# A change to a kernel

A Trainium2 kernel in raw Bass. Each change is traced through the code before it is run; then its result is given, and at the end why.

## The inputs

From the reference program:

~~~python
D_MODEL = 1024
BATCH = 1
SEQ = 512
DEPTH = 1
GRID_W = 64
CTX_LEN = 256
N_MIXERS = 4
EPS = 1e-6
N_MOD = 6
FNET_GROUPS = 4
FNET_GROUP_DIM = D_MODEL // FNET_GROUPS
NA_HEADS = 16
NA_HEAD_DIM = D_MODEL // NA_HEADS
NA_WIN_ROWS = 8
NA_WIN_COLS = 16
SG_CHUNK = 128
SG_GROUPS = 4
SG_DIM = D_MODEL
SG_GROUP_DIM = SG_DIM // SG_GROUPS
ATT_HEADS = 16
ATT_KV_HEADS = 4
ATT_GROUP = ATT_HEADS // ATT_KV_HEADS
ATT_HEAD_DIM = D_MODEL // ATT_HEADS
ATT_Q_BLOCK = 128
ROPE_THETA = 10000.0
FFN_DIM = 2816
FFN_CONV = 3
MIX_WIDTH = D_MODEL
RWKV_WIDTH = MIX_WIDTH // 2
POOL_WIDTH = MIX_WIDTH - RWKV_WIDTH
HEAD_SIZE = 64
N_HEADS = RWKV_WIDTH // HEAD_SIZE
D_DECAY_LORA = max(32, int(round(1.8 * RWKV_WIDTH ** 0.5 / 32)) * 32)
D_AAA_LORA = max(32, int(round(1.8 * RWKV_WIDTH ** 0.5 / 32)) * 32)
D_GATE_LORA = max(32, int(round(0.6 * RWKV_WIDTH ** 0.8 / 32)) * 32)
POOL_WINDOWS = (2, 4, 8, 16)
N_POOL_GROUPS = len(POOL_WINDOWS)
RWKV_COLS = sum(SPLIT_SIZES[:6])
def setup_inputs(seed=0):
    out = dict(first_inputs(seed))
    for name, value in second_inputs(seed + 1).items():
        if name != "x":
            out[name + "_2"] = value
    return out
def setup_inputs(seed=0):
    import zlib
    import numpy as np
    out = dict(_drawn_inputs(seed))
    spreads = {}
    factors = {'b_mod': 4.217,
     'g_norm_mix': 8.0,
     'g_norm_ffn': 7.515,
     'b_ffn_conv': 38.191,
     'w_lora_up_2': 7.835,
     'a0_2': 4.908,
     'ln_b_2': 8.0,
     'k_k_2': 3.08}
    for name, (base, spread) in spreads.items():
        noise = np.random.default_rng([zlib.crc32(name.encode()), seed]).standard_normal(out[name].shape)
        drawn = base * np.exp(spread * noise) if base else spread * noise
        out[name] = jnp.asarray(drawn.astype(out[name].dtype))
    for name, factor in factors.items():
        out[name] = (out[name] * factor).astype(out[name].dtype)
    return out
~~~

## The kernel

This version passes the check below. Parts that the changes do not touch are left out, as marked.

~~~python
from contextlib import ExitStack
import numpy as np
import concourse.bass as bass
from concourse import mybir
P = 128
T = 512
D = 1024
KT = D // P
F = 2816
FT = F // P
TT_ = T // P
FG = 256
NCOS = T // 2 + 2
NSIN = T // 2
NF = NCOS + NSIN
RW = 512
HS = 64
PAIRS = RW // P
CH = 64
NCH = T // CH
NCP = NCH // 2
EPS = 1e-6
GN_EPS = 64e-5
L2_EPS = 1e-12
KAPPA = float(np.exp(-0.5))
# ... lines 26 to 32 stand in the diff
U_UP0 = U_FNET + KT
U_DN0 = U_UP0 + 2 * FT
U_UP1 = U_DN0 + FT
U_DN1 = U_UP1 + 2 * FT
U_IN = U_DN1 + FT
U_OUT = U_IN + len(IN_STARTS)
U_UP2 = U_OUT + KT
U_DN2 = U_UP2 + 2 * FT
# ... lines 41 to 44 left out
Y_ORDER = sorted([("y_out", m + 1, m) for m in range(KT - Y_POOL)] + [("y_out_pool", m + 1, KT - Y_POOL + m) for m in range(Y_POOL)],
                 key=lambda y: y[1] * (9 if y[0] == "y_out_pool" else 5))
# ... lines 47 to 55 left out
NCONST = 3 * P + len(WINDOWS) * PADW
NMASK = 4 * P + len(LEVELS) * P + P
INVERT = range(2, len(LEVELS) + 1)
LAST = len(LEVELS)
# ... lines 60 to 65 stand in the diff
        if i < 2 * KT:
            n = i % 7
        elif i < 5 * KT:
# ... lines 69 to 75 left out
        last[n] = i
# ... lines 77 to 79 left out
        self.bank, self.MB, self.MK, self.TT, self.T = bank, MB, MK, TT, T
        self.U, self.X, self.AA, self.BT, self.KT, self.VT = U, X, AA, BT, KT, VT
        self.MT, self.GH, self.S, self.RP, self.y, self.ysq, self.OV, self.sd = MT, GH, S, RP, y, ysq, OV, sd
# ... lines 83 to 111 left out
def build(nc, a_vec, a_const, a_mask, a_x, a_xt, a_cs, a_wmod, a_w, a_lora, a_pool, out):
# ... lines 113 to 115 left out
    MUL, ADD, SUB, MAX = ALU.mult, ALU.add, ALU.subtract, ALU.max
    with ExitStack() as ctx:
# ... lines 118 to 123 left out
        def view(name, shape, offset, dt=f32):
            return nc.alloc_sbuf_tensor_at(name, shape, dt, offset=offset)
        def fresh(name, shape, dt=f32):
            return view(name, shape, reserve(int(np.prod(shape[1:]))), dt)
# ... lines 128 to 137 left out
        hid_hi = view("hid_hi", [P, FT * T], o_hid, f32r)
        hid_lo = view("hid_lo", [P, FT * T], o_hid + 4 * FT * T, f32r)
        o_misc = reserve(3 * D)
        o_acc = reserve(D)
        o_sums = reserve(2 * T)
        sumsq = view("sumsq", [P, T], o_sums)
        o_rstd = o_sums + 4 * T
        rstd = view("rstd", [P, T], o_rstd)
# ... lines 146 to 148 left out
        small = fresh("small", [P, 64])
        assert place[0] <= nc.sbuf_usable_end, (place[0], nc.sbuf_usable_end)
        ident, ones, bones = const[:, 0:P], const[:, P:2 * P], const[:, 2 * P:3 * P]
        inv_count = const[:, 3 * P:]
        c_silu, gain, sh_dc = small[:, 0:8], small[:, 8:16], small[:, 16:24]
        x_ss, gain2, one_minus_ka, g_both = small[:, 24:28], small[:, 28:36], small[:, 36:40], small[:, 40:48]
        y_dc, g_mid2 = small[:, 48:56], small[:, 56:64]
        def v(name, i=0, n=1):
            return vec[:, VEC[name] + i:VEC[name] + i + n]
# ... lines 158 to 169 left out
        mid_sq = view("mid_sq", [P, T], o_hid + 4 * KT * T)
# ... lines 171 to 183 left out
        o_tb = o_misc + 4 * 4 * T
        def tiles(name, first, n=1):
            return view(name, [P, n, T], o_hid + 4 * T * first)
        rAR = view("rAR", [P, 2, PAIRS, T], o_hid)
        rA, rR = rAR[:, 0, :, :], rAR[:, 1, :, :]
# ... lines 189 to 204 stand in the diff
            def w(name, shape):
                return view(f"{name}{n}", shape, places[name])
# ... lines 207 to 223 left out
        ps = ctx.enter_context(nc.psum_tensor("ps", [P, 8, T], f32))
        sems = {}
        def sem(name):
            if name not in sems:
                sems[name] = ctx.enter_context(nc.semaphore(name))
            return sems[name]
# ... lines 230 to 239 left out
        unit_used = sem("unit_used")
# ... lines 241 to 243 left out
        def step_waits(eng, p):
            def on(sems_, steps):
# ... lines 246 to 252 stand in the diff
        @block.sync
        def _(sp):
            sp.dma_start(vec[:, :], a_vec).then_inc(sem("loaded_vec"), 16)
            for t in range(TT_):
                sp.dma_start(x_tok[:, t, :], a_x[t * P:(t + 1) * P, :]).then_inc(sem(f"loaded_x{t}"), 16)
            sp.dma_start(cs_raw[:, :, :], a_cs).then_inc(sem("loaded_cs"), 16)
            sp.dma_start(const[:, :], a_const).then_inc(sem("loaded_const"), 16)
            def load_unit(u):
                if u >= RING:
                    sp.wait_ge(lo_done, u - RING + 1)
                sp.dma_start(raw[:, u % RING, :], a_w[u]).then_inc(raw_full[u % RING], 16)
# ... lines 264 to 302 left out
            sp.wait_ge(sem("chan_mm"), KT)
# ... lines 304 to 311 left out
            sp.wait_ge(sem("mod_mm"), 6)
            sp.dma_start(lora[:, :, :], a_lora[:, 0:2, :]).then_inc(sem("loaded_lora"), 16)
            sp.dma_start(g_lora[:, :], a_lora[:, 2, :]).then_inc(sem("loaded_lora"), 16)
# ... lines 315 to 321 stand in the diff
            for ready, n, m in Y_ORDER:
                sp.wait_ge(sem(ready), n)
                sp.dma_start(out[m * P:(m + 1) * P, :], act_out[:, m, :]).then_inc(sem("stored"), 16)
            sp.wait_ge(sem("stored"), 16 * KT)
        @block.gpsimd
        def _(pool):
            def low(u, slot):
                pool.wait_ge(hi_done, u + 1)
                nc.gpsimd.tensor_tensor(w_lo[:, slot, :], raw[:, slot, :], w_hi[:, slot, :].bitcast(f32), SUB).then_inc(lo_done, 1)
# ... lines 331 to 344 left out
            def sum_squares(stage):
                s = ffn_sems(stage)
                for m in range(1, KT):
                    pool.wait_ge(s["nx_sq"], m + 1)
                    if m > 1:
                        pool.wait_ge(s["nx_sum"], m - 1)
                    nc.gpsimd.tensor_tensor(sumsq[:, :], sq_buf[:, 0, :] if m == 1 else sumsq[:, :], sq_buf[:, m, :], ADD).then_inc(s["nx_sum"], 1)
# ... lines 352 to 355 left out
            low_through(U_IN + AHEAD - 1, U_OUT)
            u_next = U_OUT
            def pooling(g, win):
                def step(ins):
                    n_chain[0] += 1
# ... lines 361 to 367 stand in the diff
                while k < win:
                    dst = pool_b if src is not pool_b else pool_c
                    step(nc.gpsimd.tensor_tensor(dst[:, PADW:], src[:, PADW:], src[:, PADW - k:PADW + T - k], ADD))
                    src, k = dst, 2 * k
                inv = inv_count[:, g * PADW:(g + 1) * PADW]
                step(nc.gpsimd.tensor_tensor(src[:, PADW:2 * PADW], src[:, PADW:2 * PADW], inv, MUL))
                step(nc.gpsimd.tensor_tensor(src[:, 2 * PADW:], src[:, 2 * PADW:], inv[:, PADW - 1:PADW].to_broadcast([P, T - PADW]), MUL))
# ... lines 375 to 381 stand in the diff
                pool.wait_ge(sem("pool_chain"), n_chain[0])
            for g in range(len(WINDOWS) - 1):
                pooling(g, WINDOWS[g])
            n_step = [0, 0]
            def pair(p):
# ... lines 387 to 394 left out
                def joining(n):
# ... lines 396 to 399 left out
                    for c in range(NCP):
                        ins = nc.gpsimd.tensor_tensor(b.X[:, c, :, :], b.MB[:, c, 0:2, :], mask_lv[:, n - 1:n, :].to_broadcast([P, 2, P]), MUL)
# ... lines 402 to 428 left out
            pool.wait_ge(ffn_sems(2)["rstd"], 1)
# ... lines 430 to 432 left out
        def _(act):
            def after(s, n):
                act.wait_ge(s, n)
# ... lines 436 to 444 left out
            def chain(ins):
                n_chain[0] += 1
                ins.then_inc(a_chain, 1)
                act.wait_ge(a_chain, n_chain[0])
# ... lines 449 to 453 left out
            nc.scalar.activation(x_ss, x_ss, ACT.Sqrt, bias=v("eps"), scale=1.0 / D).then_inc(sem("x_sd"), 1)
# ... lines 455 to 477 left out
            def squares(s_new, s_sq, m, dst, ready=None):
# ... lines 479 to 481 left out
                nc.scalar.activation(dst, xT[:, m, :], ACT.Square).then_inc(s_sq, 1)
            def x0_square(m):
                squares(sem("x0_new"), sem("x0_sq"), m, sumsq[:, :] if m == 0 else sq_buf[:, m, :])
            for m in range(KT):
                high_n(U_FNET + m + AHEAD)
                if m >= SQ_LAG:
# ... lines 488 to 497 stand in the diff
                    after(sem("a_lo"), m - 1)
                nc.scalar.activation(a_buf[:, m % 2, :], t_buf[:, m % 2, :], ACT.Identity, bias=mod(SH2, m), scale=gain2[:, m:m + 1]).then_inc(sem("a_new"), 1)
                after(sem("a_new"), m + 1)
                nc.scalar.activation(act_hi[:, m, :], a_buf[:, m % 2, :], ACT.Copy).then_inc(sem("a_hi"), 1)
            def ffn(stage, u_up, u_dn):
                s = ffn_sems(stage)
                def up_pair(i, first):
                    for q in range(2):
                        j = 2 * i + q
                        for h in range(2):
                            off = u_up + 2 * q + h + AHEAD
                            high(4 * i + off, off % RING, i + off // RING)
                        if stage == 0:
                            act.wait_ge(unit_used, u_up + 2 * j + 1)
                            if not first:
                                act.wait_ge(s["hid_lo"], j - 1)
                            nc.scalar.activation(g_buf[:, q, :], ps[:, 2 * q, :], ACT.Identity, bias=b_conv(j), scale=tap(1, j)).then_inc(s["c1"], 1)
                        act.wait_ge(s["act_in"], j + 1)
                        nc.scalar.activation(g_buf[:, q, :], g_buf[:, q, :], ACT.Silu).then_inc(s["silu"], 1)
                        act.wait_ge(s["hid"], j + 1)
                        nc.scalar.activation(hid_hi[:, bass.ds(j * T, T)], g_buf[:, q, :], ACT.Copy).then_inc(s["hid_hi"], 1)
                up_pair(0, True)
                with act.Fori(1, FT // 2) as i:
                    up_pair(i, False)
                for kt in range(FT - 1):
                    high_n(u_dn + kt + AHEAD)
# ... lines 524 to 527 left out
            def next_input(s, m, g):
                after(s["x_new"], m + 1)
                nc.scalar.activation(act_hi[:, m, :], xT[:, m, :], ACT.Copy, scale=v(g, m)).then_inc(s["nx_hi"], 1)
                if m == KT - 1:
                    high_n(U_IN + AHEAD - 1)
                nc.scalar.activation(sq_buf[:, m, :], xT[:, m, :], ACT.Square).then_inc(s["nx_sq"], 1)
            after(sem("wm_used"), 5 * KT)
            ffn(0, U_UP0, U_DN0)
            s0 = ffn_sems(0)
            after(sem("g_both"), 1)
            for m in range(KT):
                after(s0["x_new"], m + 1)
                nc.scalar.activation(act_hi[:, m, :], xT[:, m, :], ACT.Copy, scale=g_both[:, m:m + 1]).then_inc(s0["nx_hi"], 1)
# ... lines 541 to 581 stand in the diff
                b = sets[p % 2]
                def did(name, ins):
# ... lines 584 to 651 left out
            act.wait_ge(vector_step[1], at(VE_STEPS, PAIRS - 1, "out"))
            mix_hi(PAIRS - 1)
            for m in range(KT):
                if m:
                    high_n(U_OUT + m + AHEAD)
# ... lines 657 to 663 stand in the diff
                nc.scalar.activation(act_out[:, m, :], xT[:, m, :], ACT.Copy, scale=v("g_last", m)).then_inc(sem("y_gained"), 1)
            for m in range(KT):
                squares(s2["x_new"], s2["nx_sq"], m, sumsq[:, :] if m == 0 else sq_buf[:, m, :])
# ... lines 667 to 673 stand in the diff
            count = {}
            def chain(ins, name=None):
                s = v_chain if name is None else sem(name)
                count[name] = count.get(name, 0) + 1
                ins.then_inc(s, 1)
                ve.wait_ge(s, count[name])
            def tt(o, a, b, op, name=None):
                chain(nc.vector.tensor_tensor(o, a, b, op), name)
            def stt(o, a, s, b, op0, op1, name=None):
                chain(nc.vector.scalar_tensor_tensor(o, a, s, b, op0, op1), name)
            def tsc(o, a, s1, s2, op0, op1, name=None):
                chain(nc.vector.tensor_scalar(o, a, s1, s2, op0, op1), name)
# ... lines 686 to 743 left out
            def x0_sum(m):
                after(sem("x0_sq"), m + 1)
                tt(sumsq[:, :], sumsq[:, :], sq_buf[:, m, :], ADD, "x0_sum")
            for m in range(KT):
# ... lines 748 to 755 left out
                if m > SQ_LAG:
                    x0_sum(m - SQ_LAG)
                if m == KT - 1:
                    x0_sum(KT - SQ_LAG)
                after(unit_used, U_FNET + m + 1)
# ... lines 761 to 770 stand in the diff
            for m in range(KT):
                if m >= 2:
                    after(sem("a_new"), m - 1)
                tt(t_buf[:, m % 2, :], xT[:, m, :], rstd[:, :], MUL, "t_new")
# ... lines 775 to 777 left out
            def ffn(stage, u_up):
                s = ffn_sems(stage)
                def tap(k, j):
                    return vec[:, bass.ds(VEC["conv"] + k * FT + j, 1)]
                def up_pair(i, first):
                    for q in range(2):
                        j = 2 * i + q
                        gate, val, g, u_ = ps[:, 2 * q, :], ps[:, 2 * q + 1, :], g_buf[:, q, :], u_buf[:, q, :]
                        if stage == 0:
                            ve.wait_ge(s["c1"], j + 1)
                            nc.vector.scalar_tensor_tensor(g[:, 1:T], gate[:, 0:T - 1], tap(0, j), g[:, 1:T], MUL, ADD).then_inc(s["c2"], 1)
                            ve.wait_ge(s["c2"], j + 1)
                            nc.vector.scalar_tensor_tensor(g[:, 0:T - 1], gate[:, 1:T], tap(2, j), g[:, 0:T - 1], MUL, ADD).then_inc(s["act_in"], 1)
                            ve.wait_ge(s["silu"], j + 1)
                            ve.wait_ge(unit_used, u_up + 2 * j + 2)
                            nc.vector.tensor_tensor(g, val, g, MUL).then_inc(s["hid"], 1)
                        else:
                            ve.wait_ge(unit_used, u_up + 2 * j + 1)
                            if not first:
                                ve.wait_ge(s["hid_lo"], j - 1)
                            nc.vector.tensor_tensor(g, gate, rstd[:, :], MUL).then_inc(s["act_in"], 1)
                            ve.wait_ge(unit_used, u_up + 2 * j + 2)
                            nc.vector.tensor_tensor(u_, val, rstd[:, :], MUL).then_inc(s["val_read"], 1)
                            ve.wait_ge(s["silu"], j + 1)
                            ve.wait_ge(s["val_read"], j + 1)
                            nc.vector.tensor_tensor(g, g, u_, MUL).then_inc(s["hid"], 1)
                        ve.wait_ge(s["hid_hi"], j + 1)
                        nc.vector.tensor_tensor(hid_lo[:, bass.ds(j * T, T)], g, hid_hi[:, bass.ds(j * T, T)].bitcast(f32), SUB).then_inc(s["hid_lo"], 1)
                up_pair(0, True)
                if stage == 0:
                    for i in range(1, 4):
                        for k in range(3 * i - 3, min(3 * i, KT)):
                            wm(GT2 * KT + k)
# ... lines 811 to 817 stand in the diff
                with ve.Fori(4 if stage == 0 else 1, FT // 2) as i:
                    up_pair(i, False)
                ve.wait_ge(s["hid_lo"], FT)
            def next_x(stage, scale, g):
                s, f = ffn_sems(stage), f"f{stage}_"
# ... lines 823 to 829 left out
                for m in range(KT):
                    after(s["down_tile"], m + 1)
                    stt(xT[:, m, :], ps[:, m, :], mod(GT2, m) if scale is None else scale, xT[:, m, :], MUL, ADD, f + "x_new")
                    if gains is not None and m:
                        low(m - 1)
                    if gains is None and m > 1:
# ... lines 836 to 842 stand in the diff
                if stage == 0:
                    after(s["nx_sq"], 1)
                    tsc(mid_sq[:, :], sq_buf[:, 0, :], g_mid2[:, 0:1], None, MUL, ALU.bypass)
# ... lines 846 to 859 stand in the diff
            next_x(0, None, None)
            ffn(1, U_UP1)
            next_x(1, 0.5, "g_in")
            chain(nc.vector.memset(pads[:, :, 0:1], 0.0))
# ... lines 864 to 911 stand in the diff
            n_step = [0, 0]
            def pair(p):
                pe_did, ve_did, ac_did, po_did = step_waits(ve, p)
# ... lines 915 to 965 left out
                for half, k, odd in (("a", 3, 0), ("b", 2, 1)):
                    pe_did(f"N{half}")
                    for c in range(odd, NCH, 2):
                        ins = nc.vector.scalar_tensor_tensor(b.S[:, c, :], bank(k)[:, (c // 2) * P:(c // 2 + 1) * P], pchunk[:, p, c:c + 1], mask_bd, MUL, MUL)
# ... lines 970 to 1001 left out
            def closing():
# ... lines 1003 to 1012 left out
                ve.wait_ge(tensor_step[1], at(PE_STEPS, PAIRS - 1, "Nb"))
# ... lines 1014 to 1016 left out
            for m in range(KT):
                after(unit_used, U_OUT + m + 1)
                tt(xT[:, m, :], ps[:, m % 4, :], xT[:, m, :], ADD, "x2_new")
                if m:
                    after(sem("x2_sq"), m + 1)
                    tt(sumsq[:, :], sumsq[:, :], sq_buf[:, m, :], ADD, "x2_sum")
# ... lines 1023 to 1029 stand in the diff
            for m in range(KT - Y_POOL):
                tt(act_out[:, m, :], act_out[:, m, :], rstd[:, :], MUL, "y_out")
        @block.tensor
        def _(pe):
# ... lines 1034 to 1076 left out
            pe.sem_inc(unit_used, 1)
            def unit_by_output(u, slot, bank, ready=None):
# ... lines 1079 to 1083 left out
                last.then_inc(unit_used, 1)
            MOD_TILES = {1: GT1, 3: SH2, KT - 2: SC2}
            for m in range(KT):
                if m == KT - 1:
                    after(sem("x0_new"), 1)
# ... lines 1089 to 1098 stand in the diff
                    for q in range(2):
                        j = 2 * i + q
                        for h in range(2):
                            off = u_up + 2 * q + h
                            if not first:
                                if stage == 0:
                                    pe.wait_ge(s["act_in"] if h == 0 else s["hid"], j - 1)
                                else:
                                    pe.wait_ge(s["act_in"] if h == 0 else s["val_read"], j - 1)
# ... lines 1108 to 1136 left out
                for m in range(KT):
                    for kt in (FT - 2, FT - 1):
                        x = slice(kt * T, (kt + 1) * T)
                        last = three(ps[:, m, :], *blk((u_dn + kt) % RING, m), hid_hi[:, x], hid_lo[:, x], False, kt == FT - 1)
                    last.then_inc(s["down_tile"], 1)
                after(s["down_tile"], KT)
                pe.sem_inc(unit_used, 2)
            ffn(0, U_UP0, U_DN0, sem("a_lo"), lambda: mod_columns(GT2))
# ... lines 1145 to 1177 stand in the diff
                if i >= 4:
# ... lines 1179 to 1185 stand in the diff
            def pair(p):
                _, ve_did, ac_did, po_did = step_waits(pe, p)
                b = sets[p % 2]
# ... lines 1189 to 1194 left out
                for k, (name, src) in enumerate((("tA", rA), ("tB", rB), ("tK", rK), ("tV", rV))):
# ... lines 1196 to 1198 left out
                    for c in range(NCP):
                        cols = slice(c * P, (c + 1) * P)
# ... lines 1201 to 1203 left out
                for k, src in (("L", rB), ("K", rK)):
                    for i in range(NCP):
# ... lines 1206 to 1213 left out
                        for c in (c0, c0 + 1):
                            cols = slice(c * P, (c + 1) * P)
# ... lines 1216 to 1336 left out
            for m in range(KT):
                if m >= RING:
                    for k in others:
# ... lines 1340 to 1348 stand in the diff
    return w.reshape(KT, P, -1, P).transpose(2, 1, 0, 3).reshape(-1, P, D)
def _tables():
    l = np.arange(T)
    cos_k, sin_k = np.arange(NCOS), np.arange(NSIN)
    cs = np.concatenate([np.cos(2 * np.pi * (np.outer(l, cos_k) % T) / T), np.sin(2 * np.pi * (np.outer(l, sin_k) % T) / T)], 1)
    cs[:, NCOS] = 0.0
    cs = cs.reshape(TT_, P, NF).transpose(1, 0, 2)
# ... lines 1356 to 1368 left out
def kernel(**inputs):
# ... lines 1370 to 1372 left out
    cs, chan, const, mask = _tables()
    w_in = g["w_in_2"][0]
    mu = np.zeros(1600 + P, np.float32)
    mu[:g["mu_shift_2"].shape[1]] = g["mu_shift_2"][0]
    eps = np.full((P, 1), EPS, np.float32)
# ... lines 1378 to 1392 left out
    lora = np.zeros((P, 3, RW), np.float32)
# ... lines 1394 to 1409 left out
~~~

## The check

Each version is built for the chip and then run in the instruction-level simulator with its race detector on. The run must end, and the outputs must be finite and agree with the reference within bounds. A version can fail by a data race, a semaphore race, a deadlock, NaN or inf, wrong values, a read of memory that it has not written, or a refusal by the build. The simulator fills memory that was never written with NaN and refuses most reads of bytes that still belong to an earlier tile. The race detector takes semaphore waits and drains, with what follows from them, as order. Queue order serves between TensorE's matmuls and transposes, except in the row-tile case below; on another engine it does not order a compute instruction's write after an earlier compute instruction's read, whatever the distance. It also counts as data races, when nothing orders them, two engines on one PSUM bank and 32-partition quadrant, reads included; two matmuls from different row tiles of one tiling mode into one bank and quadrant; and two Pool instructions in which different Q7 cores both read or both write the same 16 partitions, the cores being counted from each operand's start partition. A wait on an engine's compute instruction covers its earlier compute instructions. Most reads of SBUF or PSUM bytes last written under another tensor's name are refused, padding included.

## Change 1, to the kernel above

~~~diff
--- before.py
+++ after.py
@@ -26,7 +26,11 @@
 WINDOWS = (2, 4, 8, 16)
 PADW = 16
 LEVELS = (1, 2, 4, 8, 16, 32)
-IN_STARTS_RW = [1536, 1600] + [s + P * p for p in range(PAIRS) for s in (512, 0, 1024)]
+IN_ORDER = [("wa", 0), ("gx", 0), ("k", 0), ("k", 1), ("r", 0), ("v", 0), ("k", 2), ("r", 1), ("v", 1), ("k", 3), ("r", 2), ("v", 2), ("r", 3), ("v", 3)]
+IN_FIRST = {"wa": 1536, "gx": 1600, "k": 512, "r": 0, "v": 1024}
+IN_AT = {unit: i for i, unit in enumerate(IN_ORDER)}
+NRW = len(IN_ORDER)
+IN_STARTS_RW = [IN_FIRST[name] + P * p for name, p in IN_ORDER]
 IN_STARTS = IN_STARTS_RW + [1696 + P * g for g in range(len(WINDOWS))]
 U_DFT = 0
 U_FNET = 1
@@ -60,6 +64,9 @@
 def fnet_bank(m):
     return (m + 6) % 7
 WM_MID = 11
+STATS = ("x0", "f0", "mid", "f1", "x2", "f2")
+def turn_of(which):
+    return STATS.index(which) + 1
 def wm_places():
     last, turns, res = {}, {}, []
     for i in range(6 * KT):
@@ -189,16 +196,18 @@
         rB, rK = tiles("rB", 8, 4), tiles("rK", 12, 4)
         rV, rBonus, rG = tiles("rV", 16, 4), tiles("rBonus", 20, 4), tiles("rG", 24, 4)
         pooled = tiles("pooled", 28, 4)
-        pk, sg, ag, cs, iv, nr, sq = (tiles(n, 32 + i) for i, n in enumerate(("pk", "sg", "ag", "cs", "iv", "nr", "sqk")))
+        pk, sq = tiles("pk", 32, 2), tiles("sqk", 34, 2)
+        kkt, rt, rkt = (tiles(n, 36 + i) for i, n in enumerate(("kkt", "rt", "rkt")))
         wa, gx, scan_mask = tiles("wa", 39), tiles("gx", 40), tiles("scan_mask", 41)
         pads = view("pads", [P, 2, T + 4], o_misc + 4 * T)
-        diff = view("diff", [P, T], o_misc)
         lora = view("lora", [P, 2, RW], o_acc)
         g_lora = view("g_lora", [P, RW], o_tb)
         w_pool = view("w_pool", [P, len(WINDOWS), P], o_tb + 4 * T)
         pool_b = view("pool_b", [P, PADW + T], o_hid + 4 * T * 42)
         pool_c = view("pool_c", [P, PADW + T], o_misc)
         pchunk = fresh("pchunk", [P, PAIRS, NCH])
+        norms = fresh("norms", [P, PAIRS, 2 * TT_])
+        one_minus_mu = small[:, 0:NRW]
         assert place[0] <= nc.sbuf_usable_end, (place[0], nc.sbuf_usable_end)
         act_out = view("act_out", [P, KT, T], o_act)
         def half_set(n, **places):
@@ -246,7 +255,7 @@
                 return lambda name: eng.wait_ge(sems_[p % 2], at(steps, p, name))
             return on(tensor_step, PE_STEPS), on(vector_step, VE_STEPS), on(scalar_step, AC_STEPS), on(pool_step, PO_STEPS)
         def ffn_sems(s):
-            names = ["act_in", "silu", "hid", "hid_hi", "hid_lo", "down_tile", "x_new", "nx_sq", "nx_sum", "stat", "sd"]
+            names = ["act_in", "silu", "hid", "hid_hi", "hid_lo", "down_tile", "x_new", "nx_sq", "nx_sum"]
             names += ["c1", "c2"] if s == 0 else ["val_read"]
             names += ["nx_hi", "nx_lo"] if s < 2 else ["rstd"]
             return {n: sem(f"f{s}_{n}") for n in names}
@@ -315,7 +324,7 @@
             sp.dma_start(w_pool[:, :, :], a_pool).then_inc(sem("loaded_lora"), 16)
             load_through(U_UP0 + 20, U_OUT + 2)
             sp.wait_ge(sem("za_read"), PAIRS)
-            sp.wait_ge(ffn_sems(1)["stat"], 1)
+            sp.wait_ge(sem("stat"), turn_of("f1"))
             sp.dma_start(mask4[:, :], a_mask[:, 0:4 * P]).then_inc(sem("loaded_masks"), 16)
             sp.dma_start(mask_lv[:, :, :], a_mask[:, 4 * P:].rearrange("p (l t) -> p l t", t=P)).then_inc(sem("loaded_masks"), 16)
             load_through(U_OUT + 2, NU)
@@ -361,7 +370,7 @@
                     ins.then_inc(sem("pool_chain"), 1)
                     pool.wait_ge(sem("pool_chain"), n_chain[0])
                 x = pooled[:, g, :]
-                pool.wait_ge(sem("in_read"), 2 + 3 * PAIRS + g + 1)
+                pool.wait_ge(sem("in_read"), NRW + g + 1)
                 step(nc.gpsimd.tensor_tensor(pool_b[:, PADW:PADW + 1], x[:, 0:1], ones[:, 0:1], MUL))
                 step(nc.gpsimd.tensor_tensor(pool_b[:, PADW + 1:], x[:, 1:T], x[:, 0:T - 1], ADD))
                 src, k = pool_b, 2
@@ -375,7 +384,7 @@
                 nc.gpsimd.tensor_tensor(x, src[:, PADW:], x, SUB).then_inc(sem("pooled"), 1)
                 pool.wait_ge(sem("pooled"), g + 1)
             n_chain = [0]
-            pool.wait_ge(sem("in_read"), 2 + 3 * PAIRS)
+            pool.wait_ge(sem("in_read"), NRW)
             for b_ in (pool_b, pool_c):
                 n_chain[0] += 1
                 nc.gpsimd.memset(b_[:, 0:PADW], 0.0).then_inc(sem("pool_chain"), 1)
@@ -488,10 +497,10 @@
                     x0_square(m - SQ_LAG)
             for m in range(KT - SQ_LAG, KT):
                 x0_square(m)
-            def root(s_stat, s_sd):
-                after(s_stat, 1)
-                nc.scalar.activation(rstd[:, :], ps[:, 6, :], ACT.Sqrt, bias=v("eps"), scale=1.0 / D).then_inc(s_sd, 1)
-            root(sem("x0_stat"), sem("x0_sd"))
+            def root(which):
+                after(sem("stat"), turn_of(which))
+                nc.scalar.activation(rstd[:, :], ps[:, 6, :], ACT.Sqrt, bias=v("eps"), scale=1.0 / D).then_inc(sem("sd"), 1)
+            root("x0")
             for m in range(KT):
                 after(sem("t_new"), m + 1)
                 if m >= 2:
@@ -541,41 +550,104 @@
                 if m == KT - 1:
                     high_n(U_UP1 + AHEAD - 1)
                 nc.scalar.activation(sq_buf[:, m, :], xT[:, m, :], ACT.Square).then_inc(s0["nx_sq"], 1)
-            after(s0["stat"], 1)
-            nc.scalar.activation(sumsq[:, :], ps[:, 6, :], ACT.Sqrt, bias=v("eps"), scale=1.0 / D).then_inc(s0["sd"], 1)
+            after(sem("stat"), turn_of("f0"))
+            nc.scalar.activation(sumsq[:, :], ps[:, 6, :], ACT.Sqrt, bias=v("eps"), scale=1.0 / D).then_inc(sem("sd"), 1)
             after(sem("mid_ms"), 1)
-            nc.scalar.activation(rstd[:, :], rstd[:, :], ACT.Sqrt).then_inc(sem("mid_sd"), 1)
+            nc.scalar.activation(rstd[:, :], rstd[:, :], ACT.Sqrt).then_inc(sem("sd"), 1)
             ffn(1, U_UP1, U_DN1)
             s1 = ffn_sems(1)
             for m in range(KT):
                 next_input(s1, m, "g_in")
-            root(s1["stat"], s1["sd"])
+            root("f1")
+            def own_share(i, dst):
+                after(sem("in_read"), i + 1)
+                name, p = IN_ORDER[i]
+                if name == "k" and p >= 2:
+                    after(sem("pk_used"), p - 1)
+                if name == "r" and p:
+                    after(sem("r_used"), p)
+                nc.scalar.activation(dst, pads[:, i % 2, 1:T + 1], ACT.Copy, scale=one_minus_mu[:, i:i + 1]).then_inc(sem("in_part"), 1)
+            def in_new(name, p=0):
+                after(sem("in_new"), IN_AT[name, p] + 1)
+            def decay_gates(p):
+                b = 4 + 2 * (p % 2)
+                after(sem("za_mm"), p + 1)
+                nc.scalar.activation(rA[:, p, :], ps[:, b, :], ACT.Sigmoid, bias=v("w0", p))
+                nc.scalar.activation(rB[:, p, :], ps[:, b + 1, :], ACT.Sigmoid, bias=v("a0", p)).then_inc(sem("za_read"), 1)
+            def key_gain(p):
+                after(sem("za_read"), p + 1)
+                nc.scalar.activation(rBonus[:, p, :], rB[:, p, :], ACT.Identity, bias=one_minus_ka[:, p:p + 1], scale=v("k_a", p)).then_inc(sem("key_gain"), 1)
+            def exponentials(p):
+                after(sem("cs_ready"), p + 1)
+                nc.scalar.activation(rK[:, p, :], rR[:, p, :], ACT.Exp, scale=KAPPA)
+                nc.scalar.activation(rA[:, p, :], rA[:, p, :], ACT.Exp, scale=-KAPPA).then_inc(sem("exps"), 1)
+                nc.scalar.activation(rR[:, p, :], rR[:, p, :], ACT.Exp, scale=-KAPPA).then_inc(sem("exps"), 1)
+            def key_square(p):
+                in_new("k", p)
+                if p >= 2:
+                    after(sem("bc_mm"), p - 1)
+                nc.scalar.activation(sq[:, p % 2, :], pk[:, p % 2, :], ACT.Square, scale=v("k_k", p)).then_inc(sem("sq_ready"), 1)
+            def key_norm(p):
+                b = (4, 5, 4, 4)[p]
+                after(sem("ss_mm"), p + 1)
+                nc.scalar.activation(norms[:, p, :], ps[:, b, 0:2 * TT_], ACT.Sqrt).then_inc(sem("nr_ready"), 1)
+            def widen(p):
+                after(sem("nr_inv"), p + 1)
+                nc.scalar.activation(sq[:, p % 2, :].rearrange("q (s k) -> q s k", k=HS), norms[:, p, :].unsqueeze(2).to_broadcast([P, 2 * TT_, HS]), ACT.Copy).then_inc(sem("nr_wide"), 1)
+            def gate_out(p):
+                after(sem("g_mm"), p + 1)
+                nc.scalar.activation(rG[:, p, :], ps[:, 4 + p, :], ACT.Copy).then_inc(sem("g_read"), 1)
             for i in range(len(IN_STARTS)):
                 if U_IN + i + AHEAD < U_OUT:
                     high_n(U_IN + i + AHEAD)
+                if i >= NRW:
+                    continue
+                name, p = IN_ORDER[i]
+                if i == 5:
+                    gate_out(0)
+                    gate_out(1)
+                if i == 6:
+                    gate_out(2)
+                    gate_out(3)
+                    key_norm(0)
+                    key_norm(1)
+                    widen(0)
+                    widen(1)
+                if i == 7:
+                    key_square(2)
+                if i == 8:
+                    key_norm(2)
+                if i == 10:
+                    key_square(3)
+                if i == 11:
+                    key_norm(3)
+                own_share(i, {"wa": wa[:, 0, :], "gx": gx[:, 0, :], "k": pk[:, p % 2, :], "r": rt[:, 0, :], "v": rV[:, p, :]}[name])
                 if i == 0:
-                    after(sem("in_read"), 1)
+                    in_new("wa")
                     nc.scalar.activation(wa[0:32, 0, :], wa[0:32, 0, :], ACT.Tanh).then_inc(sem("wa_ready"), 1)
                 if i == 1:
-                    after(sem("in_read"), 2)
+                    in_new("gx")
                     nc.scalar.activation(gx[:, 0, :], gx[:, 0, :], ACT.Sigmoid).then_inc(sem("g_in"), 1)
-                if 2 <= i < 2 + 3 * PAIRS and (i - 2) % 3 == 2:
-                    p = (i - 2) // 3
-                    after(sem("za_mm"), p + 1)
-                    if p:
-                        after(sem("prep"), p)
-                    chain(nc.scalar.activation(sg[:, 0, :], ps[:, 4, :], ACT.Sigmoid, bias=v("w0", p)))
-                    nc.scalar.activation(ag[:, 0, :], ps[:, 5, :], ACT.Sigmoid, bias=v("a0", p)).then_inc(sem("za_read"), 1)
-                    after(sem("in_read"), 3 + 3 * p)
-                    nc.scalar.activation(sq[:, 0, :], pk[:, 0, :], ACT.Square, scale=v("k_k", p)).then_inc(sem("sq_ready"), 1)
-                    after(sem("ss_mm"), p + 1)
-                    nc.scalar.activation(nr[:, 0, :], ps[:, 6, :], ACT.Sqrt).then_inc(sem("nr_ready"), 1)
-                    after(sem("cs_ready"), p + 1)
-                    chain(nc.scalar.activation(iv[:, 0, :], cs[:, 0, :], ACT.Exp, scale=KAPPA))
-                    chain(nc.scalar.activation(sg[:, 0, :], sg[:, 0, :], ACT.Exp, scale=-KAPPA))
-                    nc.scalar.activation(cs[:, 0, :], cs[:, 0, :], ACT.Exp, scale=-KAPPA).then_inc(sem("exps"), 1)
-                    after(sem("g_mm"), p + 1)
-                    nc.scalar.activation(rG[:, p, :], ps[:, 7, :], ACT.Copy).then_inc(sem("g_read"), 1)
+                if i == 2:
+                    key_square(0)
+                    decay_gates(0)
+                    decay_gates(1)
+                if i == 3:
+                    key_square(1)
+                    decay_gates(2)
+                    decay_gates(3)
+                    for q in range(PAIRS):
+                        key_gain(q)
+                if i == 4:
+                    exponentials(0)
+                    exponentials(1)
+                if i == 5:
+                    exponentials(2)
+                    exponentials(3)
+                if i == 8:
+                    widen(2)
+                if i == 11:
+                    widen(3)
             n_step = [0, 0]
             def pair(p):
                 pe_did, ve_did, ac_did, po_did = step_waits(act, p)
@@ -657,7 +729,7 @@
                 squares(sem("x2_new"), sem("x2_sq"), m, sumsq[:, :] if m == 0 else sq_buf[:, m, :])
             for m in range(KT):
                 nc.scalar.activation(act_hi[:, m, :], xT[:, m, :], ACT.Copy, scale=v("g_ffn2", m)).then_inc(sem("x2_hi"), 1)
-            root(sem("x2_stat"), sem("x2_sd"))
+            root("x2")
             ffn(2, U_UP2, U_DN2)
             s2 = ffn_sems(2)
             def gained(m):
@@ -667,7 +739,7 @@
                 if m:
                     gained(m - 1)
             gained(KT - 1)
-            root(s2["stat"], s2["sd"])
+            root("f2")
         @block.vector
         def _(ve):
             after = ve.wait_ge
@@ -761,10 +833,10 @@
                 stt(xT[:, m, :], ps[:, fnet_bank(m), :], mod(GT1, m), xT[:, m, :], MUL, ADD, "x0_new")
             for m in range(KT - SQ_LAG + 1, KT):
                 x0_sum(m)
-            def inverse(s_sd, name=None):
-                after(s_sd, 1)
+            def inverse(which, name=None):
+                after(sem("sd"), turn_of(which))
                 chain(nc.vector.reciprocal(rstd[:, :], rstd[:, :]), name)
-            inverse(sem("x0_sd"))
+            inverse("x0")
             def a_low(m):
                 after(sem("a_hi"), m + 1)
                 tt(act_lo[:, m, :], a_buf[:, m % 2, :], act_hi[:, m, :].bitcast(f32), SUB, "a_lo")
@@ -811,7 +883,7 @@
                         up_pair(i, False)
                     mod_out(GT2)
                 if stage == 1:
-                    ve.wait_ge(ffn_sems(0)["sd"], 1)
+                    ve.wait_ge(sem("sd"), turn_of("f0"))
                     chain(nc.vector.reciprocal(sumsq[:, :], sumsq[:, :]))
                     for m in range(KT):
                         stt(xT[:, m, :], xT[:, m, :], v("g_mid", m), sumsq[:, :], MUL, MUL)
@@ -836,7 +908,7 @@
                         add_square(m - 1)
                 if gains is None:
                     add_square(KT - 1)
-                    inverse(s["sd"], f + "rstd")
+                    inverse("f2", f + "rstd")
                     return
                 if gains is not None:
                     low(KT - 1)
@@ -846,14 +918,14 @@
                     for m in range(1, KT):
                         after(s["nx_sq"], m + 1)
                         stt(mid_sq[:, :], sq_buf[:, m, :], g_mid2[:, m:m + 1], mid_sq[:, :], MUL, ADD, "mid_sum")
-                    after(s["sd"], 1)
+                    after(sem("sd"), turn_of("f0"))
                     tsc(rstd[:, :], ps[:, 6, :], EPS / D, EPS * EPS, MUL, ADD)
-                    after(sem("mid_stat"), 1)
+                    after(sem("stat"), turn_of("mid"))
                     stt(rstd[:, :], ps[:, 7, :], 1.0 / D, rstd[:, :], MUL, ADD, "mid_ms")
-                    after(sem("mid_sd"), 1)
+                    after(sem("sd"), turn_of("mid"))
                     chain(nc.vector.reciprocal(rstd[:, :], rstd[:, :]))
                     return
-                inverse(s["sd"])
+                inverse("f1")
             ffn(0, U_UP0)
             tt(g_mid2, v("g_mid", 0, KT), v("g_mid", 0, KT), MUL)
             tt(g_both, v("g_mid", 0, KT), v("g_ffn1", 0, KT), MUL, "g_both")
@@ -864,48 +936,89 @@
             chain(nc.vector.memset(scan_mask[:, 0, :], 1.0))
             chain(nc.vector.memset(scan_mask[:, 0, 0:T:CH], 0.0))
             tsc(one_minus_ka, v("k_a", 0, PAIRS), -1.0, 1.0, MUL, ADD)
+            tsc(one_minus_mu, v("mu", 0, NRW), -1.0, 1.0, MUL, ADD)
+            def normed(i):
+                after(unit_used, U_IN + i + 1)
+                tt(pads[:, i % 2, 1:T + 1], ps[:, i % 4, :], rstd[:, :], MUL, "in_read")
             def shifted(i, dst):
-                after(unit_used, U_IN + i + 1)
-                pad = pads[:, i % 2, :]
-                tt(pad[:, 1:T + 1], ps[:, i % 4, :], rstd[:, :], MUL)
-                tt(diff[:, :], pad[:, 0:T], pad[:, 1:T + 1], SUB)
-                stt(dst, diff[:, :], v("mu", i), pad[:, 1:T + 1], MUL, ADD, "in_read")
+                after(sem("in_part"), i + 1)
+                stt(dst, pads[:, i % 2, 0:T], v("mu", i), dst, MUL, ADD, "in_new")
+            def decay(p):
+                after(sem("za_read"), p + 1)
+                chain(nc.vector.tensor_tensor_scan(rR[:, p, :], scan_mask[:, 0, :], rA[:, p, :], 0.0, MUL, ADD))
+                tt(rA[:, p, :], rR[:, p, :], rA[:, p, :], SUB, "cs_ready")
+            def key(p):
+                after(sem("key_gain"), p + 1)
+                tt(rBonus[:, p, :], rBonus[:, p, :], pk[:, p % 2, :], MUL)
+            def key_norm(p):
+                after(sem("nr_ready"), p + 1)
+                tsc(norms[:, p, :], norms[:, p, :], L2_EPS, None, MAX, ALU.bypass)
+                chain(nc.vector.reciprocal(norms[:, p, :], norms[:, p, :]), "nr_inv")
+            def removal(p):
+                after(sem("bc_mm"), p + 1)
+                after(sem("exps"), 2 * p + 2)
+                stt(kkt[:, 0, :], pk[:, p % 2, :], v("k_k", p), ps[:, (6, 7, 4, 5)[p], :], MUL, MUL, "pk_used")
+                stt(rA[:, p, :], kkt[:, 0, :], -1.0, rA[:, p, :], MUL, MUL)
+                tt(kkt[:, 0, :], kkt[:, 0, :], rB[:, p, :], MUL)
+                tt(rB[:, p, :], kkt[:, 0, :], rK[:, p, :], MUL)
+                tt(rK[:, p, :], rBonus[:, p, :], rK[:, p, :], MUL)
+            def receptance(p):
+                if p:
+                    after(sem("bonus_mm"), p)
+                stt(rkt[:, 0, :], rt[:, 0, :], v("r_k", p), rBonus[:, p, :], MUL, MUL, "rk_ready")
+                after(sem("exps"), 2 * p + 2)
+                chain(nc.vector.tensor_copy(pchunk[:, p, :], rR[:, p, CH - 1:T:CH]))
+                tt(rR[:, p, :], rt[:, 0, :], rR[:, p, :], MUL, "r_used")
+            def bonus(p):
+                after(sem("bonus_mm"), p + 1)
+                tt(rBonus[:, p, :], ps[:, (5, 5, 4, 5)[p], :], rV[:, p, :], MUL, "prep")
             def pool_input(g):
-                i = 2 + 3 * PAIRS + g
+                i = NRW + g
                 after(unit_used, U_IN + i + 1)
                 tt(pooled[:, g, :], ps[:, i % 4, :], rstd[:, :], MUL, "in_read")
-            shifted(0, wa[:, 0, :])
-            shifted(1, gx[:, 0, :])
-            for p in range(PAIRS):
-                i = 2 + 3 * p
-                shifted(i, pk[:, 0, :])
-                shifted(i + 1, rR[:, p, :])
-                shifted(i + 2, rV[:, p, :])
-                after(sem("za_read"), p + 1)
-                chain(nc.vector.tensor_tensor_scan(cs[:, 0, :], scan_mask[:, 0, :], sg[:, 0, :], 0.0, MUL, ADD))
-                tt(sg[:, 0, :], cs[:, 0, :], sg[:, 0, :], SUB, "cs_ready")
-                after(sem("nr_ready"), p + 1)
-                tsc(nr[:, 0, :], nr[:, 0, :], L2_EPS, None, MAX, ALU.bypass)
-                chain(nc.vector.reciprocal(nr[:, 0, :], nr[:, 0, :]))
-                stt(nr[:, 0, :], pk[:, 0, :], v("k_k", p), nr[:, 0, :], MUL, MUL)
-                after(sem("exps"), p + 1)
-                stt(rA[:, p, :], nr[:, 0, :], -1.0, sg[:, 0, :], MUL, MUL)
-                tt(sq[:, 0, :], nr[:, 0, :], ag[:, 0, :], MUL)
-                tt(rB[:, p, :], sq[:, 0, :], iv[:, 0, :], MUL)
-                tsc(ag[:, 0, :], ag[:, 0, :], v("k_a", p), one_minus_ka[:, p:p + 1], MUL, ADD)
-                tt(ag[:, 0, :], ag[:, 0, :], pk[:, 0, :], MUL)
-                tt(rK[:, p, :], ag[:, 0, :], iv[:, 0, :], MUL)
-                if p == PAIRS - 1:
-                    pool_input(0)
-                stt(pk[:, 0, :], rR[:, p, :], v("r_k", p), ag[:, 0, :], MUL, MUL, "rk_ready")
-                chain(nc.vector.tensor_copy(pchunk[:, p, :], cs[:, 0, CH - 1:T:CH]))
-                tt(rR[:, p, :], rR[:, p, :], cs[:, 0, :], MUL)
-                if p == PAIRS - 1:
-                    pool_input(1)
-                after(sem("bonus_mm"), p + 1)
-                tt(rBonus[:, p, :], ps[:, 6, :], rV[:, p, :], MUL, "prep")
-            pool_input(2)
-            pool_input(3)
+            for i, (name, p) in enumerate(IN_ORDER):
+                if i == 6:
+                    removal(0)
+                normed(i)
+                if i == 7:
+                    removal(1)
+                    key(1)
+                if i == 9:
+                    removal(2)
+                if i == 12:
+                    removal(3)
+                shifted(i, {"wa": wa[:, 0, :], "gx": gx[:, 0, :], "k": pk[:, p % 2, :], "r": rt[:, 0, :], "v": rV[:, p, :]}[name])
+                if i == 3:
+                    decay(0)
+                    decay(1)
+                if i == 4:
+                    decay(2)
+                    decay(3)
+                    key(0)
+                if i == 5:
+                    receptance(0)
+                    key_norm(0)
+                    key_norm(1)
+                if i == 7:
+                    receptance(1)
+                    bonus(0)
+                if i == 8:
+                    key_norm(2)
+                    key(2)
+                if i == 9:
+                    bonus(1)
+                if i == 10:
+                    receptance(2)
+                if i == 11:
+                    key_norm(3)
+                    key(3)
+                if i == 12:
+                    receptance(3)
+                    bonus(2)
+                if i == 13:
+                    bonus(3)
+            for g in range(len(WINDOWS)):
+                pool_input(g)
             after(unit_used, U_OUT)
             ve.sem_inc(sem("in_done"), 1)
             after(sem("loaded_masks"), 32)
@@ -1023,7 +1136,7 @@
             for m in range(KT):
                 after(sem("x2_hi"), m + 1)
                 stt(act_lo[:, m, :], xT[:, m, :], v("g_ffn2", m), act_hi[:, m, :].bitcast(f32), MUL, SUB, "x2_lo")
-            inverse(sem("x2_sd"))
+            inverse("x2")
             ffn(2, U_UP2)
             next_x(2, 0.5, None)
             after(sem("y_gained"), KT)
@@ -1089,10 +1202,10 @@
                 unit_by_output(U_FNET + m, (U_FNET + m) % RING, fnet_bank(m), sem("f_lo") if m == 0 else None)
                 if m in MOD_TILES:
                     mod_columns(MOD_TILES[m])
-            def stat(s_sum, n, s_stat, bank=6, sums=sumsq[:, :]):
+            def stat(s_sum, n, bank=6, sums=sumsq[:, :]):
                 after(s_sum, n)
-                nc.tensor.matmul(ps[:, bank, :], ones, sums, start=True, stop=True).then_inc(s_stat, 1)
-            stat(sem("x0_sum"), KT - 1, sem("x0_stat"))
+                nc.tensor.matmul(ps[:, bank, :], ones, sums, start=True, stop=True).then_inc(sem("stat"), 1)
+            stat(sem("x0_sum"), KT - 1)
             def ffn(stage, u_up, u_dn, ready, mid):
                 s = ffn_sems(stage)
                 def up_pair(i, first):
@@ -1145,33 +1258,75 @@
             s0, s1, s2 = (ffn_sems(i) for i in range(3))
             def mid_stats():
                 after(s0["x_new"], KT)
-                stat(s0["nx_sum"], KT - 1, s0["stat"])
-                stat(sem("mid_sum"), KT - 1, sem("mid_stat"), 7, mid_sq[:, :])
+                stat(s0["nx_sum"], KT - 1)
+                stat(sem("mid_sum"), KT - 1, 7, mid_sq[:, :])
             ffn(1, U_UP1, U_DN1, s0["nx_lo"], mid_stats)
+            def decay_product(p):
+                b = 4 + 2 * (p % 2)
+                cols = slice(p * P, (p + 1) * P)
+                after(sem("wa_ready"), 1)
+                after(sem("loaded_lora"), 48)
+                if p >= 2:
+                    after(sem("za_read"), p - 1)
+                nc.tensor.matmul(ps[:, b, :], lora[:, 0, cols], wa[:, 0, :], start=True, stop=True)
+                nc.tensor.matmul(ps[:, b + 1, :], lora[:, 1, cols], wa[:, 0, :], start=True, stop=True).then_inc(sem("za_mm"), 1)
+            def gate_product(p):
+                after(sem("g_in"), 1)
+                after(sem("za_read"), PAIRS - 1 + p // 2)
+                nc.tensor.matmul(ps[:, 4 + p, :], g_lora[:, p * P:(p + 1) * P], gx[:, 0, :], start=True, stop=True).then_inc(sem("g_mm"), 1)
+            def key_sums(p):
+                b = (4, 5, 4, 4)[p]
+                after(sem("sq_ready"), p + 1)
+                if p < 2:
+                    after(sem("g_read"), p + 1)
+                else:
+                    after(sem("pk_used"), (1, 3)[p - 2])
+                for t in range(TT_):
+                    last = nc.tensor.matmul(ps[:, b, 2 * t:2 * t + 2], sq[:, p % 2, t * P:(t + 1) * P], bones[:, 0:P:HS], start=True, stop=True)
+                last.then_inc(sem("ss_mm"), 1)
+            def key_scale(p):
+                after(sem("nr_wide"), p + 1)
+                if p < 2:
+                    after(sem("g_read"), p + 3)
+                for t in range(TT_):
+                    last = nc.tensor.matmul(ps[:, (6, 7, 4, 5)[p], t * P:(t + 1) * P], sq[:, p % 2, t * P:(t + 1) * P], ident, start=True, stop=True)
+                last.then_inc(sem("bc_mm"), 1)
+            def bonus_product(p):
+                after(sem("rk_ready"), p + 1)
+                if p == 1:
+                    after(sem("prep"), 1)
+                nc.tensor.matmul(ps[:, (5, 5, 4, 5)[p], :], bones, rkt[:, 0, :], start=True, stop=True).then_inc(sem("bonus_mm"), 1)
             def small_products(i):
-                if 2 <= i < 2 + 3 * PAIRS and (i - 2) % 3 == 1:
-                    p = (i - 2) // 3
-                    cols = slice(p * P, (p + 1) * P)
-                    after(sem("wa_ready"), 1)
-                    after(sem("loaded_lora"), 48)
-                    if p:
-                        after(sem("za_read"), p)
-                    nc.tensor.matmul(ps[:, 4, :], lora[:, 0, cols], wa[:, 0, :], start=True, stop=True)
-                    nc.tensor.matmul(ps[:, 5, :], lora[:, 1, cols], wa[:, 0, :], start=True, stop=True).then_inc(sem("za_mm"), 1)
-                    after(sem("g_in"), 1)
-                    if p:
-                        after(sem("g_read"), p)
-                    nc.tensor.matmul(ps[:, 7, :], g_lora[:, cols], gx[:, 0, :], start=True, stop=True).then_inc(sem("g_mm"), 1)
-                if 2 <= i < 2 + 3 * PAIRS and (i - 2) % 3 == 2:
-                    p = (i - 2) // 3
-                    after(sem("sq_ready"), p + 1)
-                    if p:
-                        after(sem("prep"), p)
-                    nc.tensor.matmul(ps[:, 6, :], bones, sq[:, 0, :], start=True, stop=True).then_inc(sem("ss_mm"), 1)
-                if 5 <= i < 5 + 3 * PAIRS and (i - 5) % 3 == 1:
-                    p = (i - 5) // 3
-                    after(sem("rk_ready"), p + 1)
-                    nc.tensor.matmul(ps[:, 6, :], bones, pk[:, 0, :], start=True, stop=True).then_inc(sem("bonus_mm"), 1)
+                if i == 2:
+                    decay_product(0)
+                    decay_product(1)
+                if i == 3:
+                    decay_product(2)
+                    decay_product(3)
+                if i == 4:
+                    gate_product(0)
+                    gate_product(1)
+                if i == 5:
+                    gate_product(2)
+                    gate_product(3)
+                    key_sums(0)
+                    key_sums(1)
+                if i == 6:
+                    bonus_product(0)
+                    key_scale(0)
+                    key_scale(1)
+                if i == 7:
+                    key_sums(2)
+                if i == 8:
+                    bonus_product(1)
+                    key_scale(2)
+                if i == 10:
+                    key_sums(3)
+                if i == 11:
+                    key_scale(3)
+                    bonus_product(2)
+                if i == 13:
+                    bonus_product(3)
             for i in range(len(IN_STARTS)):
                 if i == 0:
                     after(s1["x_new"], KT)
@@ -1179,7 +1334,7 @@
                     after(sem("in_read"), i - 3)
                 unit_by_output(U_IN + i, (U_IN + i) % RING, i % 4, s1["nx_lo"] if i == 0 else None)
                 if i == 0:
-                    stat(s1["nx_sum"], KT - 1, s1["stat"])
+                    stat(s1["nx_sum"], KT - 1)
                 small_products(i)
             after(sem("in_done"), 1)
             n_step = [0, 0]
@@ -1340,9 +1495,9 @@
                         out_block(m, k, k == 0, False)
                 out_block(m, PAIRS - 1, False, True)
             after(sem("x2_new"), KT)
-            ffn(2, U_UP2, U_DN2, sem("x2_lo"), lambda: stat(sem("x2_sum"), KT - 1, sem("x2_stat")))
+            ffn(2, U_UP2, U_DN2, sem("x2_lo"), lambda: stat(sem("x2_sum"), KT - 1))
             after(s2["x_new"], KT)
-            stat(s2["nx_sum"], KT - 1, s2["stat"])
+            stat(s2["nx_sum"], KT - 1)
 def _columns(a):
     return np.asarray(a).reshape(-1, P).T
 def _by_output(w):
~~~

### Trace

1. The hunks, in order.
- Header: IN_STARTS_RW becomes a 14-unit IN_ORDER; NRW = 14. STATS and turn_of give one count per statistic.
- Buffers: pk and sq get two tiles each (32-33, 34-35); kkt, rt, rkt at 36-38; new norms; one_minus_mu = small[:, 0:14]; diff, sg, ag, cs, iv, nr go.
- Semaphores: the per-stage stat and sd become single "stat" and "sd"; sync and Pool waits follow.
- Scalar: root by turn; own_share, decay_gates, key_gain, exponentials, key_square, key_norm, widen, gate_out replace the old per-pair block.
- Vector: normed, shifted, decay, key, key_norm, removal, receptance, bonus replace the old loop.
- Tensor: stat loses its semaphore argument; small_products is split over banks 4-7.

2. Units. The list holds wa, gx and four each of k, r, v: 14, equal to the old 2 + 3*4. U_OUT and the Pool wait `in_read >= NRW` therefore keep their values. The host's unit and mu arrangement is partly left out; the shown `IN_STARTS_RW` starts are 1536, 1600, 512, 640, 0, 1024, 768 and so on, right for their names.

3. Shared "stat" and "sd". Could turns be mixed? TensorE issues x0, f0, mid, f1, x2, f2, matching STATS. ScalarE increments sd at x0, f0 and mid (`after(sem("mid_ms"), 1)`), then f1, x2, f2. Each sem has one incrementing engine, and each waiter asks for its turn. TensorE completes in program order, and consecutive sd increments have waits between them. This closes; sync waits for turn_of("f1") = 4, the same event as before.

4. Storage. Do new names read stale bytes? pk is first written by own_share(2), sq by key_square, rt by own_share(4), kkt by removal, rkt by receptance, norms by key_norm: each before its first read and under its own name. one_minus_mu covers small columns 0-13, the old c_silu and part of gain, same tensor name; the last printed use of gain there is before the FFNs. Growth is norms, 4*8 fp32 = 128 bytes; no space concern is visible.

5. First units. TensorE unit 0 goes to bank 0, and `normed(0)` writes pads[:, 0, 1:T+1], in_read = 1. ScalarE own_share(0) waits in_read 1, writes wa, in_part = 1. `shifted(0)` waits in_part 1, in_new = 1. ScalarE then runs Tanh, wa_ready = 1. Unit 2 on pads slot 0: normed(2) follows shifted(1), which waited in_part 2, and shifted(0) was chained, so both readers of slot 0 are finished. No race here.

6. Banks 4-7 at i = 2. decay_product(0) writes banks 4, 5; decay_product(1) writes 6, 7. Earlier readers: the x_new reads are covered by `after(s1["x_new"], KT)`, and root("f1") on bank 6 precedes Tanh on ScalarE, whose wa_ready is waited for. At i = 3, decay_product(2) waits za_read 1, decay_product(3) waits 2. Closed.

7. Progress to unit 4, as a deadlock test. ScalarE i = 2: own_share(2), key_square(0) on in_new 3, decay_gates(0), (1) on za_mm 1, 2, which TensorE gives after unit 2. i = 3: own_share(3) needs in_read 4 (VectorE normed(3), unit 3 finished), key_square(1), gates 2 and 3 on za_mm 3, 4; TensorE needs only za_read 1, 2. VectorE i = 3: decay(0) on za_read 1 gives cs_ready 1, decay(1) gives 2. TensorE unit 4 needs in_read 1. VectorE normed(4) gives in_read 5, own_share(4) writes rt, then ScalarE enters exponentials(0). Everything waited for is supplied by work already able to run, so this point is reached.

8. decay_gates. `rA` is written without an increment and `rB` increments za_read. A wait on a compute instruction covers the engine's earlier compute ones, so VectorE's `after(sem("za_read"), p + 1)` covers rA. Ordered.

9. exponentials(p). The lines are:
`after(sem("cs_ready"), p + 1)`
`activation(rK[:, p, :], rR[:, p, :], ACT.Exp, scale=KAPPA)`
`activation(rA[:, p, :], rA[:, p, :], ACT.Exp, scale=-KAPPA).then_inc(sem("exps"), 1)`
`activation(rR[:, p, :], rR[:, p, :], ACT.Exp, scale=-KAPPA).then_inc(sem("exps"), 1)`
The removed block had `chain(...)` around the iv and sg activations; chain increments a_chain and makes ScalarE wait for it. That put a wait between the read of cs by the iv activation and the in-place write of cs. Is there a substitute?

10. For p = 0 the first activation reads rR[:, 0, :], 512 fp32 per partition, and the third writes the same bytes. Between them stands only the rA activation. It increments exps, but ScalarE never waits on exps; only VectorE does, in removal and receptance. The first activation increments nothing. So the write follows an earlier read on one ScalarE queue with no wait or drain. The check states that queue order on an engine other than TensorE does not order a write after an earlier read, whatever the distance. The Trainium skill's ScalarE and PSUM pages call the queue strict FIFO, which is issue order; the Vector page warns that even a pipeline drain there does not make same-engine dependences safe without a semaphore. The pair is unordered for p = 0, and again for p = 1, 2, 3: the only waits between calls are on cs_ready, before each call's own read.

11. Could some other order link the read to the write indirectly? The cs_ready wait precedes the read, and nothing after it is waited on before the write. No link exists.

12. Later places, briefly. gate_product(2) waits za_read 4 and writes bank 6 after its readers; key_sums(0) waits g_read 1 before bank 4. removal(0) before normed(6) waits bc_mm 1: TensorE key_scale(0) at i = 6 needs nr_wide 1, from ScalarE widen(0) before own_share(6), which needs VectorE key_norm(0) at i = 5, which needs ss_mm 1 from TensorE i = 5. No cycle. own_share(6) rewrites pk slot 0 after pk_used 1, given by removal(0); key(0) read that slot earlier under chain. own_share(7) rewrites rt after r_used 1, given by receptance(0) at i = 5. These close.

13. Weighing. The arithmetic of exponentials looks right if the queue is obeyed, and no deadlock appears up to there. The unordered read and in-place write of rR on ScalarE is present on every schedule and is met at unit 4, ahead of the later tail. The forecast is a report from the race detector on rR.

Verdict before the run: it fails with a data race (chance of passing: 6 in 100).

### Result

The version failed with a data race.

~~~text
PsumBankConflict: PSUM bank conflict (core 0): PE WRITE(ps) and the earlier Activation READ(ps) both use PSUM bank 5, partitions 0-31, and nothing orders them: the earlier instruction is Activation instruction #413 and engine PE is only synchronized with Activation instructions through #402.
Prior Instruction I-1463 : ACT Activation wait:S[ss_mm]>=2 out=[dt.float32@norms_105_set+8:[[32, 128], [1, 8]]] in=[dt.float32@ps_set+2560:[[4096, 128], [1, 8]], 0, 1, 0] func=ActivationFunctionType.Sqrt  update:S[nr_ready]++1
Current Instruction I-5981 :  PE Matmult wait:S[rk_ready]>=1 out=[dt.float32@ps_set+2560:[[4096, 128], [1, 512]]] in=[dt.float32@rkt_94_set:[[512, 128], [1, 512]], dt.float32@const_60_set+256:[[448, 128], [1, 128]]] start_tensor_calc=True stop_tensor_calc=True tile_size=(128, 128) tile_position=(0, 0)  update:S[bonus_mm]++1
~~~

## Trying a fix

The message sets PE's matmul into bank 5, `bonus_product(0)` with `rk_ready`>=1, against Activation #413, `key_norm(1)`, which reads bank 5 after `ss_mm`>=2 and gives `nr_ready`. PE knows Activation only through #402. VectorE runs `receptance(0)` before its waits on `nr_ready`, so `rk_ready` covers no key norm, and at i == 6 the bonus precedes `key_scale`, whose `nr_wide` wait would cover it. The change's `(5, 5, 4, 5)[p]` choice puts this bonus in bank 5, which `key_norm(1)` reads. PE needs `nr_ready`>=2 there; moving the bonus behind `key_scale` would also do but reorders work. The other reuses of banks 4 to 7 carry waits. The message does not name step 10's slip: `exponentials` overwrites `rR` without waiting for its read, which a wait on `exps` at 2p+1 orders.

~~~diff
--- before.py
+++ after.py
@@ -582,4 +582,5 @@
                 nc.scalar.activation(rK[:, p, :], rR[:, p, :], ACT.Exp, scale=KAPPA)
                 nc.scalar.activation(rA[:, p, :], rA[:, p, :], ACT.Exp, scale=-KAPPA).then_inc(sem("exps"), 1)
+                after(sem("exps"), 2 * p + 1)
                 nc.scalar.activation(rR[:, p, :], rR[:, p, :], ACT.Exp, scale=-KAPPA).then_inc(sem("exps"), 1)
             def key_square(p):
@@ -1294,4 +1295,6 @@
             def bonus_product(p):
                 after(sem("rk_ready"), p + 1)
+                if p == 0:
+                    after(sem("nr_ready"), 2)
                 if p == 1:
                     after(sem("prep"), 1)
~~~

`nr_ready` reaches 2 from `ss_mm` 2, given at i == 5 on PE, so the new wait closes bank 5 and makes no cycle. The `exps` wait counts the `rA` activation just issued, which covers the earlier `rR` read. No count or space changes. The remaining waits of units 7 to 13 trace through without a cycle. What stays open is the left-out storage of masks and pair sets, where a hidden overlap could still show. Chance of passing: 82 in 100.

The patched version gave wrong values.

~~~text
output 0 (1, 512, 1024): relative error 2.310e-01 (under 2e-2 is asked for); farthest at (0, 0, 965): 2.239638566970825 for 3.726020336151123
~~~

### A second try, on top of the first

The run shows the bank 5 fault gone and no race left in the report; wrong values, which the race had hidden, now show: relative error 2.310e-01 where under 2e-2 is asked. `key_gain(p)` leaves only the gain, `rB` times `k_a` plus `one_minus_ka`, in `rBonus`. `key(p)` multiplies `pk` into it, and the last line of `removal(p)` forms `rK` from the product. Keys 0, 2 and 3 run at i == 4, 8 and 11, before removals at 6, 9 and 12. At i == 7 the change writes `removal(1)` and then `key(1)`, so `rK` of pair 1 lacks the key factor, while `receptance(1)` sees the right `rBonus`. VectorE's chained order makes this wrong without a race. `key(1)` has to come first; the other printed orders and formulas agree with the removed loop.

~~~diff
--- before.py
+++ after.py
@@ -983,6 +983,6 @@
                 normed(i)
                 if i == 7:
+                    key(1)
                     removal(1)
-                    key(1)
                 if i == 9:
                     removal(2)
~~~

`key(1)` needs `key_gain` 2 and `pk` slot 1, both ready since unit 3, and slot 1 is rewritten only by `own_share(9)` after `pk_used` 2, which now follows `key(1)`. No count or bank use changes, so no deadlock or race should arise. The swap restores `rK` of pair 1. The risk is a second value error, such as a left-out later use of `small` columns 0 to 13. Chance of passing: 90 in 100.

The patched version passed the check.

The run confirms the swap: with `key(1)` ahead of `removal(1)` the values agree, and the patch cures that fault. It was not run on a chip. The forecast's "rewritten only by `own_share(9)`" is false: `shifted(9)` also writes `pk` slot 1, after it. The `exps` wait, kept from the first try, was never tested alone, so its need is not proven.

## Why change 1 failed

The rule that decides bank 5, from the check and the Trainium skill's PSUM page, is that two engines on one bank and quadrant need an order, reads included. Before the change VectorE waited for `nr_ready` ahead of the line that raised `rk_ready`, so the bonus product's wait covered ScalarE's square root.

On a chip the PSUM page says a TensorE write meeting a ScalarE read raises `PSUM_COLLISION` and mostly spoils the read, so an actual overlap would do harm; none was run on a chip.

The second fault has another rule: waits keep a chained order and do not make it the right one. The removed loop multiplied `pk` into `ag` on the line just before it formed `rK`, so the product was always complete.

The trace in hindsight. The outcome came by a wrong cause. Steps 9 to 11 and 13 decided it, on `exponentials`.

Step 13, "The forecast is a report from the race detector on rR", proved false: ScalarE issues all four `exponentials` calls at i = 4 and 5, before I-1463 at i = 6. The first run did not report them, and stopped at bank 5. Step 10's "The pair is unordered" follows the check's stated rule, and no printed wait refutes it. The patched version adds a wait there, so its pass does not show whether the check would have refused the pair without one. Other parts of step 10 are false. The strict FIFO queue it cites is on the Trainium skill's PSUM and TensorE pages, and the Vector page's warning is about a read after a write, not the write after a read at issue. The waits between the `exponentials` calls are not only on `cs_ready`: `gate_out(0)`, `gate_out(1)` and `own_share(5)` wait between the second and the third, though none of these waits stands between a read of `rR` and its write.

Step 12 tested `key_sums`, `gate_product(2)` and `removal(0)`, but never `bonus_product(0)`, where bank 5 and `rk_ready` stand. It also tested `key(0)` against `pk` slot 0 but missed the order of `removal(1)` and `key(1)`, a wrong-value fault. Step 4's "last printed use of gain" has no support: only the definition of `gain` is printed, and its uses are in left-out lines.

To carry over. When small products are rescheduled over shared PSUM banks, list for each TensorE write the last reader of that bank on every engine, and check that a wait already passed was raised after that read. Then check, for each tile updated in place, that every reader stands after the update it needs.
